# A change to a kernel

A Trainium2 kernel in Tile. Each change is traced through the code before it is run; then its result is given, and at the end why.

## The inputs

From the reference program:

~~~python
D_MODEL = 1024
BATCH = 1
SEQ = 512
DEPTH = 1
D_RNN = 1344
RNN_BLOCKS = 16
RNN_BLOCK_W = D_RNN // RNN_BLOCKS
RNN_CONV_W = 4
LRU_C = 8.0
N_HEADS = 16
N_KV = 4
HEAD_DIM = 64
GROUP = N_HEADS // N_KV
CMP_LEN = 32
CMP_STRIDE = 16
CMP_HIDDEN = 128
SEL_LEN = 64
N_SELECT = 16
WINDOW = 512
Q_BLOCK = 64
D_FF = 3 * D_MODEL
FFN_CONV_W = 3
EPS = 1e-6
NEG = -1e30
FORCE = 1e6
kernel_name = 'hybrid_rglru_nsa_convffn'
_drawn_inputs = setup_inputs
def setup_inputs(seed: int = 0) -> dict:
    key = jax.random.key(seed)
    k = jax.random.split(key, 28)
    def nrm(kk, shape, scale):
        return jax.random.normal(kk, shape, jnp.float32) * scale
    d, hd = D_MODEL, HEAD_DIM
    n_in = 2 * D_RNN + N_HEADS * hd + 6 * N_KV * hd + 3 * N_HEADS + 2 * d
    u = jax.random.uniform(k[9], (D_RNN,), jnp.float32, 0.9, 0.999)
    sg = u ** (1.0 / LRU_C)
    lam = jnp.log(sg) - jnp.log1p(-sg)
    return {
        'x': nrm(k[0], (BATCH, SEQ, d), 1.0),
        'norm1_g': 1.0 + nrm(k[1], (d,), 0.02),
        'w_in': nrm(k[2], (d, n_in), d ** -0.5),
        'rnn_conv_w': nrm(k[3], (RNN_CONV_W, D_RNN), RNN_CONV_W ** -0.5),
        'rnn_conv_b': nrm(k[4], (D_RNN,), 0.02),
        'rg_w_a': nrm(k[5], (RNN_BLOCKS, RNN_BLOCK_W, RNN_BLOCK_W), RNN_BLOCK_W ** -0.5),
        'rg_b_a': nrm(k[6], (D_RNN,), 0.02),
        'rg_w_x': nrm(k[7], (RNN_BLOCKS, RNN_BLOCK_W, RNN_BLOCK_W), RNN_BLOCK_W ** -0.5),
        'rg_b_x': nrm(k[8], (D_RNN,), 0.02),
        'lru_lambda': lam,
        'w_rnn_out': nrm(k[10], (D_RNN, d), D_RNN ** -0.5),
        'q_norm_g': 1.0 + nrm(k[11], (hd,), 0.02),
        'k_cmp_norm_g': 1.0 + nrm(k[12], (hd,), 0.02),
        'k_slc_norm_g': 1.0 + nrm(k[13], (hd,), 0.02),
        'k_win_norm_g': 1.0 + nrm(k[14], (hd,), 0.02),
        'cmp_pe_k': nrm(k[15], (CMP_LEN, hd), 0.1),
        'cmp_w1_k': nrm(k[16], (CMP_LEN * hd, CMP_HIDDEN), (CMP_LEN * hd) ** -0.5),
        'cmp_w2_k': nrm(k[17], (CMP_HIDDEN, hd), CMP_HIDDEN ** -0.5),
        'cmp_pe_v': nrm(k[18], (CMP_LEN, hd), 0.1),
        'cmp_w1_v': nrm(k[19], (CMP_LEN * hd, CMP_HIDDEN), (CMP_LEN * hd) ** -0.5),
        'cmp_w2_v': nrm(k[20], (CMP_HIDDEN, hd), CMP_HIDDEN ** -0.5),
        'w_attn_out': nrm(k[21], (N_HEADS * hd, d), (N_HEADS * hd) ** -0.5),
        'w_out': nrm(k[22], (d, d), d ** -0.5),
        'norm2_g': 1.0 + nrm(k[23], (d,), 0.02),
        'w_up': nrm(k[24], (d, 2 * D_FF), d ** -0.5),
        'ffn_conv_w': nrm(k[25], (FFN_CONV_W, 2 * D_FF), FFN_CONV_W ** -0.5),
        'ffn_conv_b': nrm(k[26], (2 * D_FF,), 0.02),
        'w_down': nrm(k[27], (D_FF, d), D_FF ** -0.5),
    }
def setup_inputs(seed=0):
    import zlib
    import numpy as np
    out = dict(_drawn_inputs(seed))
    spreads = {}
    factors = {'norm1_g': 6.662,
     'rg_b_a': 24.75,
     'rg_b_x': 8.0,
     'q_norm_g': 8.0,
     'k_cmp_norm_g': 50.155,
     'k_slc_norm_g': 8.0,
     'k_win_norm_g': 8.0,
     'cmp_pe_k': 8.0,
     'cmp_pe_v': 27.536,
     'norm2_g': 15.532,
     'ffn_conv_b': 15.375,
     'rnn_conv_b': 3.635}
    for name, (base, spread) in spreads.items():
        noise = np.random.default_rng([zlib.crc32(name.encode()), seed]).standard_normal(out[name].shape)
        drawn = base * np.exp(spread * noise) if base else spread * noise
        out[name] = jnp.asarray(drawn.astype(out[name].dtype))
    for name, factor in factors.items():
        out[name] = (out[name] * factor).astype(out[name].dtype)
    return out
~~~

## The kernel

This version passes the check below. Parts that the changes do not touch are left out, as marked.

~~~python
from contextlib import ExitStack, nullcontext
import numpy as np
import concourse.bass as bass
import concourse.tile as tile
from concourse import mybir
F32 = mybir.dt.float32
F32R = mybir.dt.float32r
I32 = mybir.dt.int32
AF = mybir.ActivationFunctionType
ALU = mybir.AluOpType
AX = mybir.AxisListType
PSUM = bass.MemoryType.PSUM
S = 512
D = 1024
D_RNN = 1344
D_FF = 3072
CH = 126
NCH = 11
NEG = -8e30
EPS = 1e-6
KO = D // 128
FC = D_FF // 128
P_G1, P_G2, P_KS, P_KW, P_KC, P_QG = 0, 8, 16, 17, 18, 19
P_CW, P_CB, P_BA, P_BX, P_LAM = 20, 64, 75, 86, 97
P_FW, P_FB = 108, 252
NP_ = 300
C_ID, C_ONE, C_MASK, C_CM, C_C01, C_BO, C_RM, C_HL = 0, 128, 256, 768, 896, 1024, 1026, 1030
NC_ = 1032
FILLS = [("q", 2), ("q", 3), ("qn", 1), ("k", 1), ("mga", 0), ("mga", 1), ("q", 4), ("q", 5), ("kf", 2), ("qn", 2),
         ("v", 1), ("mga", 2), ("q", 6), ("mga", 3), ("q", 7), ("qn", 3)]
FILLS += [("mga", 4), ("kf", 3)] + [("mga", c) for c in range(5, 8)] + [("mgr", c) for c in range(8)]
FILL_RATE = 1.8
PRO = 5
FILL_MORE = {(0, 0): 2, (0, 1): 1.5, (1, 5): 0.8, (4, 0): 0.8, (4, 1): 1.5, (4, 2): 1.2, (4, 3): 0.5, (7, 3): 1, (8, 0): 2, (12, 1): 2, (15, 1): 1}
FILL_CP = 1.2
LAG = 2
STEPS = (1, 1, 2, 2, 0, 0)
CMP_AT, CSTEP = 3, 4
MS_L0, MS_L, KL1, KL2, QN_L = 4, 3, 12, 14, 6
MS1, RT1, SQ_W = 3, 8, 4
VP0 = (2, 2)
HPRI = 200
WARM = 9
DVE_LO = (("q", 0), ("w1v", 0))
NPL = 6
DLAST = 2
SUM_AT, SUM_RATE = 20, ((43, 1.0), (66, 2.4), (82, 16.0), (116, 2.0), (999, 3.0))
WLEAD = 2
EARLY = "mmSSSmmSSmmm"
RNN_STEPS = ("rx0 rx1 rx2 rx3 rg0 rx4 rx5 rg1 scan0 rgate0 rgate1 rg2 rgate2 rgate3 rx6 gelu0 rx7 rgate4 rgate5 rg3 "
             "scan1 rx8 rx9 rgate6 rx10 rgate7 gelu1 rgate8 rg4 rg5 scan2 rgate9 gelu2")
RNN_STEPS = [(s.rstrip("0123456789"), int(s.lstrip("abcdefghijklmnopqrstuvwxyz"))) for s in RNN_STEPS.split()]
MERGE = ("roa0 roa1 roa2 rob0 a0 a1 roa3 b0 b1 roa4 rob1 a2 b2 roa5 a3 b3 roa6 rob2 a4 b4 a5 b5 roa7 rob3 "
# ... lines 54 to 78 left out
PLAN = weight_plan()
WIDX = {(n, c): i for i, (n, c, _) in enumerate(PLAN)}
def drain(g):
    while True:
        try:
            next(g)
        except StopIteration as e:
            return e.value
def rows(c):
    return min(CH, D_RNN - CH * c)
class Kern:
    def __init__(self, tc, nc, a, out):
        self.tc, self.nc, self.a, self.out = tc, nc, a, out
        self.wpos = 0
        self.wpri = 0
        self.pool_lo = False
        self.wready = {}
        self.sum_steps = self.sums()
        self.sum_at = SUM_AT
        self.sum_done = NPL - 1
        self.rp2 = None
    def wtiles(self, rp=None, one=True):
        one = one and rp is not None
        raw = (rp or self.wp).tile([128, 1024], F32, name="wraw", bufs=1 if one else 2)
        hi = self.wp.tile([128, 1024], F32R, name="whi", bufs=3)
        lo = self.wp.tile([128, 1024], F32R, name="wlo", bufs=3)
        return raw, hi, lo
    def _wprep(self, i, rp=None, pri=None):
        nc = self.nc
        name, c, n = PLAN[i]
        more = self.rp2 if rp is None and i % 2 else None
        if name == "w2":
            raw = self.ea.tile([128, n], F32, name="w2r")
            hi, lo = (self.wp.tile([128, 1024], F32R, name=t, bufs=3) for t in ("whi", "wlo"))
        else:
            raw, hi, lo = self.wtiles(rp or more, more is None)
        w = self.a["w"][i, :, :n]
        if name in ("u1", "u2", "u3"):
            while self.sum_done < c:
                next(self.sum_steps)
            s = lambda n: self.ws[c][32 * n:32 * n + 32].rearrange("r (p x) -> (r p) x", p=4)
            q = {"u1": ((0, 512, w[:, 0:512]), (512, 1024, s(3))),
                 "u2": ((0, 512, s(0)), (512, 1024, s(1))),
                 "u3": ((0, 512, s(2)), (512, 1024, w[:, 512:1024]))}[name]
        else:
            q = ((0, n, w),)
        for o, e, src in q:
            dma = nc.sync.dma_start(raw[:, o:e], src)
        while self.sum_at <= i:
            with self.tc.issue_after(dma.ins):
                next(self.sum_steps, None)
            self.sum_at += next(r for n, r in SUM_RATE if self.sum_at < n)
        with self.tc.high_priority(self.wpri if pri is None else pri):
            self.last_hi = nc.scalar.copy(hi[:, :n], raw[:, :n])
            if self.pool_lo and (name, c) not in DVE_LO:
                for o in range(0, n, 256):
                    e = slice(o, min(o + 256, n))
                    nc.gpsimd.tensor_sub(lo[:, e], raw[:, e], hi[:, e].bitcast(F32))
            else:
                e = 512 if name == "rob" else n
                nc.vector.tensor_sub(lo[:, :e], raw[:, :e], hi[:, :e].bitcast(F32))
        if name == "rob":
            r = rows(NCH - 1)
            b = lambda x: x[:r, 512:].rearrange("p (m b c) -> p m b c", m=2, b=2)[:, :, 1]
            with self.tc.high_priority(HPRI):
                nc.vector.tensor_sub(b(hi), b(raw), b(hi).bitcast(F32))
        if name == "rg" and n == 1024:
            x = hi[:, 512:]
            with self.tc.high_priority(HPRI):
                nc.scalar.activation(x, x.bitcast(F32), AF.Copy, scale=self.cc[:, C_HL:C_HL + 1])
                nc.vector.scalar_tensor_tensor(x, lo[:, 512:].bitcast(F32), self.cc[:, C_HL + 1:C_HL + 2],
                                               x.bitcast(F32), ALU.mult, ALU.add)
        self.wready[(name, c)] = (hi, lo)
    def w(self, name, c, ahead=1):
        i = WIDX[(name, c)]
        while self.wpos <= min(i + ahead, len(PLAN) - 1):
            self._wprep(self.wpos)
            self.wpos += 1
        return self.wready.pop((name, c))
    def mm3(self, ps, wt, cols, rhs, first, last, rows=128):
        nc = self.nc
        wh, wl = (w[:rows, cols] for w in wt)
        xh, xl = (x[:rows] for x in rhs)
        nc.tensor.matmul(ps, wh, xh, start=first, stop=False)
        nc.tensor.matmul(ps, wh, xl, start=False, stop=False)
        nc.tensor.matmul(ps, wl, xh, start=False, stop=last)
    def proj_g(self, name, c):
        wt = self.w(name, c)
        ps = self.mmps()
        for k in range(KO):
            self.mm3(ps, wt, slice(128 * k, 128 * k + 128), (self.xh[:, k], self.xl[:, k]), k == 0, k == KO - 1)
            yield
        return ps
    def mmps(self):
        if self.early is None:
            return self.ps.tile([128, S], F32, name="mm", bufs=self.mmb)
        tag = EARLY[self.early]
        self.early += 1
        return self.ps.tile([128, S], F32, name="em", tag={"m": "mm", "S": "S"}[tag], bufs={"m": 2, "S": 3}[tag])
    def proj(self, name, c):
        return drain(self.proj_g(name, c))
    def split(self, hi, lo, src):
        self.nc.scalar.copy(hi, src)
        self.nc.vector.tensor_sub(lo, src, hi.bitcast(F32))
    def rsqrt(self, y, m, t):
        v = self.nc.vector
        v.tensor_scalar(y.bitcast(I32), m.bitcast(I32), -0.5, 1597463007.0, op0=ALU.mult, op1=ALU.add)
        v.tensor_mul(t, y, y)
        v.tensor_mul(t, t, m)
        v.scalar_tensor_tensor(t, t, -10.0 / 3, t, ALU.add, ALU.mult)
        v.scalar_tensor_tensor(y, t, 5.0, y, ALU.add, ALU.mult)
        v.tensor_mul(t, y, y)
        v.scalar_tensor_tensor(t, t, -0.5 * (3.0 / 8) ** 3, m, ALU.mult, ALU.mult)
        v.scalar_tensor_tensor(y, t, 1.5 * 3.0 / 8, y, ALU.add, ALU.mult)
    def norm_in(self, k, x, gcol):
        nc = self.nc
        g = self.pp[:, gcol + k:gcol + k + 1]
        nc.scalar.activation(self.xh[:, k], x, AF.Copy, scale=g)
        return nc.vector.scalar_tensor_tensor(self.xl[:, k], x, g, self.xh[:, k].bitcast(F32), ALU.mult, ALU.subtract)
    def norm_sq(self, k, x, pool):
        nc = self.nc
        if k == 0:
            self.sqa = pool.tile([128, S], F32, name="sqa")
            nc.scalar.activation(self.sqa, x, AF.Square)
        else:
            sq = pool.tile([128, S], F32, name="sq", bufs=2)
            nc.scalar.activation(sq, x, AF.Square)
            nc.gpsimd.tensor_tensor(self.sqa, self.sqa, sq, ALU.add)
    def build(self):
        tc, nc, a = self.tc, self.nc, self.a
        tp = lambda name, **kw: tc.tile_pool(name=name, bufs=1, reuse_waits="tile", **kw)
        L = ExitStack()
        with L:
            L.enter_context(tp("rpad", side="right")).tile([128, 56], F32, name="rpad")
# ... lines 213 to 215 left out
            drp = self.drp = L.enter_context(tc.tile_pool(name="drp", bufs=1, space=bass.MemoryType.DRAM))
            self.mg = {}
            for n in ("mga", "mgr"):
                for c in range(8):
                    self.mg[n, c] = drp.tile([128, S], F32, name=f"{n}{c}")
            self.pp = self.cst.tile([128, NP_], F32, name="pp")
            self.cc = self.cst.tile([128, NC_], F32, name="cc")
            self.ones = self.cst.tile([128, 128], F32R, name="ones")
            self.rstd = self.cst.tile([128, S], F32, name="rstd")
            self.rstdt = self.cst.tile([128, 4], F32, name="rstdt")
            nc.scalar.dma_start(self.pp[:, P_G1:P_G1 + KO], a["pp"][:, P_G1:P_G1 + KO])
            self.ident = self.cc[:, C_ID:C_ID + 128]
            self.xh = xp.tile([128, KO, S], F32R, name="xh")
            self.xl = xp.tile([128, KO, S], F32R, name="xl")
            R2 = ExitStack()
            with R2:
                with tp("at") as self.at, ExitStack() as at_ps, tc.manual_schedule(engines={mybir.EngineType.PE}):
# ... lines 233 to 235 left out
                    with tp("ea1", side="right") as self.ea:
                        pss = self.norm1()
                    with tp("ea2", side="right") as self.ea:
                        self.before_heads(pss)
                    self.early = None
                    otp = R2.enter_context(tp("otp", side="right"))
                    self.ot = otp.tile([128, KO, S], F32, name="ot")
# ... lines 243 to 252 left out
                self.ma = mgp.tile([128, KO, S], F32, name="ma")
                PB = ExitStack()
# ... lines 255 to 258 left out
            with tp("hgp", side="right") as self.hgp:
                self.hgh, self.hgl = {}, {}
                self.wpri = HPRI
                with tp("rnn") as self.rn:
                    self.rnn()
                self.wpri = 0
                with tp("mrg") as self.mr:
                    self.mh = self.mr.tile([128, KO, S], F32R, name="mh")
                    self.ml = self.mr.tile([128, KO, S], F32R, name="ml")
                    self.merge()
                    self.xn = mgp.tile([128, KO, S], F32, name="xn", tag="ma")
# ... lines 270 to 273 left out
    def run(self, g):
        while True:
            try:
                next(g)
            except StopIteration as e:
                return e.value
            self.tick()
    def norm1(self):
# ... lines 282 to 285 left out
        x = at.tile([128, KO, S], F32, name="x")
        msp = self.ps.tile([128, S], F32, name="msp", tag="O", bufs=1)
        warm = self.ea.tile([128, S], F32R, name="warm")
        nc.vector.memset(warm.bitcast(F32), 0.0)
        wt = [self.wtiles(), self.wtiles()]
        n = 256
        c = [slice(n * j, n * j + n) for j in range(4)]
        for j in range(4):
            for i in range(2):
                nc.sync.dma_start(wt[i][0][:, c[j]], a["w"][i, :, c[j]])
                nc.sync.dma_start(x[:, 2 * j + i], a["x"][:, 2 * j + i])
        nc.sync.dma_start(self.pp[:, KO:], a["pp"][:, KO:])
        for _ in range(WARM):
            nc.tensor.matmul(msp, warm[:, 0:128], warm, start=True, stop=True)
        nc.vector.memset(self.ones.bitcast(F32), 1.0)
        pss = [self.mmps() for _ in range(2)]
        for j in range(4):
            for i in range(2):
                k = 2 * j + i
                raw, hi, lo = wt[i]
                self.split(hi[:, c[j]], lo[:, c[j]], raw[:, c[j]])
                xl = self.norm_in(k, x[:, k], P_G1)
                if i == 1:
                    for kk in (k - 1, k):
                        for ps, w in zip(pss, wt):
                            self.mm3(ps, w[1:], slice(128 * kk, 128 * kk + 128), (self.xh[:, kk], self.xl[:, kk]),
                                     kk == 0, kk == KO - 1)
                if k == KO - 1:
                    self._wprep(2, self.ea, 20)
                    nc.sync.dma_start(self.cc, a["cc"])
        self.wpos = 3
        sqa = at.tile([128, S], F32, name="sqa")
        for k in range(KO):
            if k == SQ_W:
                self._wprep(3)
                self.wpos = 4
            sq = sqa if k == 0 else at.tile([128, S], F32, name="sq", bufs=3)
            with self.tc.issue_after(self.last_hi.ins):
                nc.scalar.activation(sq, x[:, k], AF.Square)
            if k:
                with self.tc.issue_after(xl.ins):
                    nc.vector.tensor_tensor(sqa, sqa, sq, ALU.add)
        self.rstd2t = self.cst.tile([128, 4], F32, name="rstd2t")
        e = at.tile([128, 4, 128], F32, name="rse")
        def token_rstd():
            ms = msp[:, 0:8].rearrange("p (t c) -> p t c", t=4)
            for t in range(4):
                nc.tensor.matmul(ms[:, t], sqa[:, 128 * t:128 * t + 128], self.cc[:, C_ONE:C_ONE + 2],
                                 start=True, stop=True)
            m = at.tile([128, 4], F32, name="rsm")
            w = at.tile([128, 4], F32, name="rsw")
            with self.tc.high_priority(HPRI):
                nc.vector.tensor_scalar(m, ms[:, :, 0], 1.0 / D, EPS, op0=ALU.mult, op1=ALU.add)
                self.rsqrt(self.rstdt, m, w)
                nc.scalar.copy(e, self.rstdt.rearrange("p (t o) -> p t o", o=1).to_broadcast([128, 4, 128]))
            nc.vector.scalar_tensor_tensor(self.rstd2t, self.rstdt, 1.0 / 64, self.rstdt, ALU.mult, ALU.mult)
        def row_rstd():
            pt = self.ps.tile([128, S], F32, name="T", bufs=2)
            for t in range(4):
                nc.tensor.transpose(pt[:, 128 * t:128 * t + 128], e[:, t], self.ident)
            with self.tc.high_priority(HPRI):
                nc.scalar.copy(self.rstd, pt)
        self.later(KO + MS1, token_rstd)
        self.later(KO + RT1, row_rstd)
        for c in range(2):
            pss.append(self.run(self.proj_g("vc", c)))
        return pss
    def before_heads(self, pss):
        nc, at = self.nc, self.at
        self.gkq = self.cst.tile([128, 3], F32, name="gkq")
        nc.vector.tensor_scalar(self.gkq, self.pp[:, P_KS:P_KS + 3], self.pp[:, P_QG:P_QG + 1], None, op0=ALU.mult)
        self.G = at.tile([128, 4, 48], F32, name="G")
        self.kfull, self.kraw, self.qs, self.rq, self.V, self.qms = {}, {}, {}, {}, {}, {}
        self.compress_in("k", pss[:2])
        self.compress_in("v", pss[2:])
# ... lines 361 to 364 left out
        for g in range(2):
            for x in range(2):
                self.later(1, lambda g=g, x=x: self.k_fin(g, x))
        self.run(self.compress_hid("v"))
        self.run(self.q_proj(1))
        self.later(4, lambda: self.q_norm(0))
        v = self.v_pair0()
        c = self.compress_out()
# ... lines 373 to 377 left out
        self.run(v)
    def later(self, n, f, short=False):
        self.queue.append([n, f, short])
    def tick(self):
        for e in self.queue:
            e[0] -= 1
        self.due(0 if self.gather else len(self.queue))
    def due(self, n):
        while self.queue and self.queue[0][0] <= 0 and (n or not self.queue[0][2]):
            n -= self.queue[0][2]
            self.queue.pop(0)[1]()
    def short_ps(self, shape):
        tag, n = ("S", 3) if self.gather else ("T", 2)
        return self.ps.tile(shape, F32, name="sp", tag=tag, bufs=n)
# ... lines 392 to 395 left out
        def fill(n):
            due[0] += n
            while due[0] >= 1:
                due[0] -= 1
                next(fills, None)
                self.tick()
        S0 = self.scores(0)
        for _ in range(6):
# ... lines 404 to 412 left out
        def mid():
            self.due(1)
            next(cs, None)
# ... lines 416 to 433 left out
    def fills(self):
        nc = self.nc
        for kind, c in FILLS:
# ... lines 437 to 447 left out
            else:
                ps = yield from self.proj_g(kind, c)
                g = self.mgo.tile([128, S], F32, name="mgo", bufs=2)
                if kind == "mga":
                    nc.scalar.copy(g, ps)
                else:
                    nc.vector.tensor_mul(g, ps, self.rstd)
                nc.sync.dma_start(self.mg[kind, c], g)
    def compress_in(self, kind, pss):
        nc, at = self.nc, self.ea
        f = at.tile([128, 4, 8, 35], F32, name="cf", bufs=1)
        nc.sync.dma_start(f[:, :, :, 32:35], self.a["pe" + kind])
        for c in range(2):
            ps = pss[c]
            pv = ps.rearrange("p (q m s) -> p s m q", q=32, m=8, s=2)
            rv = self.rstd.rearrange("p (q m s) -> p s m q", q=32, m=8, s=2)
            for g in range(2):
                for par in range(2):
                    o = slice(64 * par, 64 * par + 64)
                    i = slice(64 * g, 64 * g + 64)
                    nc.vector.tensor_tensor(f[o, 2 * c + g, :, 0:32], pv[i, par], rv[i, par], ALU.mult)
        ch = at.tile([128, 2, 4, 8, 35], F32R, name="ch" + kind, tag="ch", bufs=2)
        flat = lambda t: t.rearrange("p g m q -> p (g m q)")
        setattr(self, "ch" + kind, ch)
        def rest():
            with nullcontext() if kind == "k" else self.tc.issue_after(self.last_sq.ins):
                nc.scalar.copy(flat(ch[:, 0]), flat(f))
            nc.vector.tensor_sub(flat(ch[:, 1]), flat(f), flat(ch[:, 0]).bitcast(F32))
        if kind == "k":
            rest()
        else:
            self.later(2 * KO + 1, rest)
    def compress_hid(self, kind):
        nc, at = self.nc, self.ea
        ch = getattr(self, "ch" + kind)
        ps = self.mmps()[:, 0:272].rearrange("p (s g i) -> p s g i", s=2, g=4)
        for m in range(16):
            if m % 8 == 0:
                wh, wl = self.w("w1" + kind, m // 8)
            col = slice(128 * (m % 8), 128 * (m % 8) + 128)
            q = m // 8
            nc.tensor.matmul(ps.rearrange("p s g i -> p (s g) i"), wh[:, col],
                             ch[:, :, :, m % 8, q:q + 34].rearrange("p s g i -> p (s g) i"),
                             start=(m == 0), stop=False)
            nc.tensor.matmul(ps[:, 0], wl[:, col], ch[:, 0, :, m % 8, q:q + 34],
                             start=False, stop=(m == 15))
            if m % 3 == 2:
                yield
        t = at.tile([128, 4, 34], F32, name="ct", bufs=2)
        nc.scalar.copy(t, ps[:, 1])
        nc.vector.tensor_add(t, t, ps[:, 0])
        b = at.tile([128, 1], F32, name="cb", bufs=2)
        nc.vector.tensor_copy(b, t[:, 0, 32:33])
        hid = at.tile([128, 4, 32], F32, name="hid" + kind)
        nc.scalar.activation(hid, t[:, :, 0:32], AF.Gelu_apprx_tanh, bias=b)
        if kind == "k":
            self.hk = at.tile([128, 2, 128], F32R, name="hk")
            self.split(self.hk[:, 0], self.hk[:, 1], hid.rearrange("p g i -> p (g i)"))
        else:
            self.hv = [at.tile([128, 4, 4, 32], F32R, name=n) for n in ("hv", "hvl")]
            h4 = hid.rearrange("p g (o i) -> p g o i", o=1).to_broadcast([128, 4, 4, 32])
            with self.tc.high_priority(HPRI):
                nc.scalar.copy(self.hv[0], h4)
                nc.vector.tensor_sub(self.hv[1], h4, self.hv[0].bitcast(F32))
    def compress_out(self):
# ... lines 513 to 515 left out
        ps = self.mmps()[:, 0:256].rearrange("p (g d) -> p g d", g=4)
# ... lines 517 to 522 left out
        self.vc2 = keep.tile([128, 2, 4, 64], F32R, name="vc2")
        self.split(self.vc2[:, 0], self.vc2[:, 1], ps)
        yield
        ps = self.mmps()[:, 0:128]
        self.mm3(ps, (w2h, w2l), slice(0, 128), (hk[:, 0], hk[:, 1]), True, True)
        kc = at.tile([128, 128], F32, name="kcn")
        k2 = at.tile([128, 128], F32, name="kc2")
        y = at.tile([128, 128], F32, name="kcy")
        t = at.tile([128, 128], F32, name="kct")
        nc.scalar.copy(kc, ps)
        nc.scalar.activation(k2, ps, AF.Square)
        self.kcs = keep.tile([128, 4, 2, 32], F32R, name="kcs")
        def rest():
            ms = self.ps.tile([128, 128], F32, name="T", bufs=2)
            nc.tensor.matmul(ms, self.cc[:, C_ONE:C_ONE + 128], k2, start=True, stop=True)
            nc.vector.tensor_scalar(k2, ms, 1.0 / 128, EPS, op0=ALU.mult, op1=ALU.add)
            self.rsqrt(y, k2, t)
            nc.vector.scalar_tensor_tensor(kc, kc, self.gkq[:, 2:3], y, ALU.mult, ALU.mult)
            kv = kc.rearrange("p (g i) -> p g i", g=4)
            self.split(self.kcs[:, :, 0], self.kcs[:, :, 1], kv)
        self.later(2, rest)
    def head_ms(self, ps, dst):
        nc, at = self.nc, self.at
        sq = at.tile([128, S], F32, name="hsq", tag="scr", bufs=2)
        with self.tc.high_priority(HPRI):
            self.last_sq = nc.scalar.activation(sq, ps, AF.Square)
        def rest():
            ms = self.short_ps([128, 4, 2])
            for t in range(4):
                nc.tensor.matmul(ms[:, t], sq[:, 128 * t:128 * t + 128], self.cc[:, C_BO:C_BO + 2], start=True, stop=True)
            nc.vector.tensor_copy(dst, ms)
        self.later(self.ms_l, rest, True)
    def head_rms(self, dst, msb, n, post):
        nc, at = self.nc, self.at
        bc = lambda t: t.rearrange("p (t o) -> p t o", o=1).to_broadcast([128, 4, n])
        y = at.tile([128, 4, n], F32, name="rmy", bufs=2)
        t = at.tile([128, 4, n], F32, name="rmt", bufs=2)
        nc.vector.tensor_tensor(msb, msb, bc(self.rstd2t), ALU.mult)
        nc.vector.tensor_scalar(msb, msb, EPS, None, op0=ALU.add)
        self.rsqrt(y, msb, t)
        nc.vector.scalar_tensor_tensor(dst, y, post, bc(self.rstdt), ALU.mult, ALU.mult)
    def k_pair(self, p):
        nc, at = self.nc, self.at
        raws = []
        msb = at.tile([128, 4, 4], F32, name="kms", bufs=2)
        for x, name in enumerate(("ks", "kw")):
            ps = yield from self.proj_g(name, p)
            raw = at.tile([128, S], F32, name="kraw", bufs=2)
            self.head_ms(ps, msb[:, :, 2 * x:2 * x + 2])
            nc.scalar.copy(raw, ps)
            raws.append(raw)
        rk = at.tile([128, 4, 4], F32, name="rk", bufs=2)
        def scale(x):
            pb = self.short_ps([128, S])
            for t in range(4):
                nc.tensor.transpose(pb[:, 128 * t:128 * t + 128], es[x][:, t].rearrange("p g o -> p (g o)"), self.ident)
            nc.vector.scalar_tensor_tensor(raws[x], raws[x], self.gkq[:, x:x + 1], pb, ALU.mult, ALU.mult)
        def chain():
            self.head_rms(rk, msb, 4, 1.0)
            expand(0)
        def expand(x):
            es[x] = at.tile([128, 4, 2, 64], F32, name="rke", tag="scr", bufs=2)
            for t in range(4):
                nc.scalar.copy(es[x][:, t], rk[:, t, 2 * x:2 * x + 2].rearrange("p (g o) -> p g o", o=1)
                                      .to_broadcast([128, 2, 64]))
        es = {}
        self.later(4, chain)
        self.later(KL1, lambda: scale(0), True)
        self.later(KL1, lambda: expand(1))
        self.later(KL2, lambda: scale(1), True)
        self.kraw[p] = raws
    def k_fin(self, g, x):
        nc, at = self.nc, self.at
        if x == 0:
            self.kfull[g] = tuple(at.tile([128, 2, S], F32R, name=n, bufs=2) for n in ("kh", "kl"))
# ... lines 598 to 600 left out
        o = slice(64 - i.start, 128 - i.start)
        with self.tc.issue_after(self.last_exp.ins) if g == 3 else nullcontext():
            nc.scalar.copy(kh[i, x], raw[i])
            nc.vector.tensor_sub(kl[i, x], raw[i], kh[i, x].bitcast(F32))
            nc.scalar.copy(kh[o, x], kh[i, x].bitcast(F32))
            nc.vector.tensor_copy(kl[o, x], kl[i, x].bitcast(F32))
    def q_proj(self, c):
        nc, at = self.nc, self.at
        ps = yield from self.proj_g("q", c)
        if c % 2 == 0:
            self.qms[c // 2] = at.tile([128, 4, 4], F32, name="qms", bufs=2)
        self.head_ms(ps, self.qms[c // 2][:, :, 2 * (c % 2):2 * (c % 2) + 2])
        for g in range(2):
            q = at.tile([128, S], F32R, name="qs", bufs=8)
            i = slice(64 * g, 64 * g + 64)
            o = slice(64 - 64 * g, 128 - 64 * g)
            nc.scalar.copy(q[i], ps[i])
            nc.vector.tensor_sub(q[o], ps[i], q[i].bitcast(F32))
            self.qs[2 * c + g] = q
    def q_norm(self, g):
        rq = self.at.tile([128, 4, 4], F32, name="rq", bufs=2)
        self.head_rms(rq, self.qms[g], 4, 0.125)
        self.rq[g] = rq
    def v_pair0(self):
        nc, at = self.nc, self.at
        n, kk = 304, 3
        pss = [self.ps.tile([128, n], F32, name="v0", tag=t, bufs=b) for t, b in (("S", 3), ("S", 3), ("O", 1), ("S", 3))]
        for k in range(KO):
            if k % kk == 0:
                wh, wl = self.w("v0", k // kk)
            col = slice(n * (k % kk), n * (k % kk) + n)
            for ts in ((range(4),) if k % kk == 0 else (range(2), range(2, 4))):
                for x, w in ((self.xh, wh), (self.xl, wh), (self.xh, wl)):
                    for t in ts:
                        nc.tensor.matmul(pss[t], x[:, k, 128 * t:128 * t + 128], w[:, col], start=(k == 0 and x is self.xh and w is wh),
                                         stop=(k == KO - 1 and w is wl))
                yield
# ... lines 638 to 648 left out
    def v_split(self, p, t, ps):
        nc = self.nc
        rs = self.rstdt[:, t:t + 1]
        v = self.at.tile([128, 4, 128], F32R, name="v", bufs=8)
        pv = ps[:, 0:256].rearrange("p (a d) -> p a d", a=4)
        nc.scalar.activation(v[:, :, 0:64], pv, AF.Copy, scale=rs)
        nc.vector.scalar_tensor_tensor(v[:, :, 64:128], pv, rs, v[:, :, 0:64].bitcast(F32), ALU.mult, ALU.subtract)
        self.V[(p, t)] = v
    def v_pair(self, p):
        nc, at = self.nc, self.at
        n, kk = 256, 4
        ws = [self.w(f"v{p}", j, ahead=0) for j in range(2)]
        for t in range(4):
            ps = self.ps.tile([128, n], F32, name="mm", bufs=self.mmb)
# ... lines 663 to 672 left out
    def cmp_scores(self, g):
        nc, at = self.nc, self.at
        s = self.hd.tile([128, 4, 4, 32], F32, name="cs", bufs=1)
        lo = self.hd.tile([128, 4, 4, 32], F32, name="cl", bufs=1)
        for r2 in range(2):
            ps = self.ps.tile([128, 2, 4, 64], F32, name="S", bufs=3)
# ... lines 679 to 690 left out
        m = self.hd.tile([128, 16], F32, name="cmx", bufs=2)
        nc.vector.tensor_reduce(m, s3, axis=AX.X, op=ALU.max)
        b16 = lambda t: t.rearrange("p (a o) -> p a o", o=1).to_broadcast([128, 16, 32])
        rqt = self.hd.tile([128, 4, 4], F32, name="rqt", bufs=2)
# ... lines 695 to 698 left out
        sm = self.hd.tile([128, 16], F32, name="csm", bufs=2)
# ... lines 700 to 704 left out
        p = self.hd.tile([128, 4, 4, 32], F32, name="cl", bufs=1)
# ... lines 706 to 708 left out
    def cmp_probs(self, g):
        nc, at = self.nc, self.at
        p = self.cp
        T = self.ps.tile([128, S], F32, name="T", bufs=2)
        for t in range(4):
            nc.tensor.transpose(T[:, 128 * t:128 * t + 128], p[:, t].rearrange("p r i -> p (r i)"), self.ident)
        self.pc = [self.hd.tile([128, S], F32R, name=f"cp{r}", bufs=1) for r in range(2)]
# ... lines 716 to 721 left out
        self.vcp = self.hd.tile([128, 2, 128], F32R, name="vcp", bufs=1)
# ... lines 723 to 725 left out
    def scores(self, h):
# ... lines 727 to 732 left out
        mx = self.hd.tile([128, 2, 4], F32, name="mx", bufs=2)
        sm = self.hd.tile([128, 2, 4], F32, name="sm", bufs=2)
        bs = self.hd.tile([128, 2, 4], F32, name="bs", bufs=2)
        s = {}
        for i, xs in ((0, (0, 1)), (1, (0, 1)), (2, (0,)), (3, (0,)), (2, (1,)), (3, (1,))):
# ... lines 738 to 740 left out
            ps = self.ps.tile([128, len(xs), n], F32, name="S", bufs=3)
            nc.tensor.matmul(ps, qt, kh[:, xs[0]:xs[-1] + 1, 0:n], start=True, stop=False)
            nc.tensor.matmul(ps, qt, kl[:, xs[0]:xs[-1] + 1, 0:n], start=False, stop=True)
            for x in xs:
                s[i, x] = self.hd.tile([128, n], F32, name=f"s{i}", bufs=4)
# ... lines 746 to 760 left out
    def attend(self, h, s, mid):
        nc, at = self.nc, self.at
        g, p = h // 4, h // 8
        if h == 0:
            self.hd.tile([128, 48], F32, name="hpad")
        O = self.ps.tile([128, S], F32, name="O", bufs=1)
        first = [True]
        def pv(lhsT, rhs, q0, last=False):
            for n, r in enumerate(rhs):
                nc.tensor.matmul(O[:, q0:S], lhsT, r, start=first[0], stop=(last and n == len(rhs) - 1))
                first[0] = False
        pend = []
        for bank in ([(0, 0)], [(0, 1), (0, 3)], [(1, 1), (1, 3)], [(1, 0)], [(0, 2), (1, 2)]):
            T = self.ps.tile([128, S], F32, name="T", bufs=2)
# ... lines 775 to 779 left out
            th = self.hd.tile([128, S], F32R, name="pth", bufs=5)
            tl = self.hd.tile([128, S], F32R, name="ptl", bufs=5)
# ... lines 782 to 803 left out
        t = at.tile([128, S], F32, name="olo", tag="scr", bufs=2)
        nc.scalar.copy(t[0:64], O[64:128])
        nc.vector.tensor_tensor(self.ot[o, h // 2], O[0:64], t[0:64], ALU.add)
    def out_split(self, otl):
        self.oh = otl.tile([128, KO, S], F32R, name="oh")
        self.ol = otl.tile([128, KO, S], F32R, name="ol")
        for k in range(KO):
            self.split(self.oh[:, k], self.ol[:, k], self.ot[:, k])
    def renorm(self, k):
        nc = self.nc
        x = self.xr.tile([128, S], F32, name="xr", bufs=2)
        nc.sync.dma_start(x, self.a["x"][:, k])
        nc.vector.tensor_mul(x, x, self.rstd)
        self.norm_in(k, x, P_G1)
    def attn_out(self):
# ... lines 819 to 824 left out
        for m in range(8):
            wt = self.w("ao", m)
            ps = self.ps.tile([128, S], F32, name="mm", bufs=self.mmb)
# ... lines 828 to 833 left out
            if m == 3:
                with self.tc.issue_after(ins):
                    self.c8 = self.lru_c8()
                    self.npw = self.cst.tile([128, 3 * FC + 8], F32, name="npw")
# ... lines 838 to 841 left out
    def tab(self, *args, **kw):
        with self.tc.issue_after(self.last_tab.ins):
            self.last_tab = self.nc.scalar.activation(*args, **kw)
    def lru_exp(self):
        lam = self.pp[:, P_LAM:P_LAM + NCH]
        self.lt = self.cst.tile([128, NCH], F32, name="lt")
        self.ly = self.cst.tile([128, NCH], F32, name="ly")
        self.nc.vector.tensor_scalar(self.lt, lam, -1.0, None, op0=ALU.mult)
        self.nc.vector.tensor_tensor(self.lt, self.lt, lam, ALU.max)
        self.tab(self.ly, self.lt, AF.Exp, scale=-1.0)
    def lru_c8(self):
        nc = self.nc
        lam = self.pp[:, P_LAM:P_LAM + NCH]
        c8 = self.cst.tile([128, NCH], F32, name="c8")
        t, y = self.lt, self.ly
        s = self.cst.tile([128, NCH], F32, name="ls")
# ... lines 858 to 871 left out
    def rnn(self):
# ... lines 873 to 876 left out
        gs = {NCH - 1: self.hgp.tile([128, S], F32, name="g", tag=f"l{NCH - 1}")}
        def rx(c):
            ps = self.proj("rx", c)
            u = rn.tile([128, S + 32], F32, name="u", bufs=2)[:, 0:S + 3]
# ... lines 881 to 884 left out
            xc = rn.tile([128, S], F32, name="xc", bufs=6)
# ... lines 886 to 888 left out
            xch = rn.tile([128, S], F32R, name="xch", bufs=5)
            xcl = rn.tile([128, S], F32R, name="xcl", bufs=5)
            self.split(xch, xcl, xc)
            if (c ^ 1) < NCH:
                st[c ^ 1] = rn.tile([128, S], F32R, name="st", bufs=4)
# ... lines 894 to 897 left out
        def gates(t, xs):
# ... lines 899 to 902 left out
            for o in range(n)[::-1]:
                for gi in range(2):
                    pss[o, gi] = self.ps.tile([128, S], F32, name="mm", bufs=self.mmb)
                    b = gi * n + o
                    self.mm3(pss[o, gi], wt, slice(128 * b, 128 * b + 128), xs[o][1:], True, n == 1, rows(2 * t + o))
            for o in range(n)[::-1]:
# ... lines 909 to 914 left out
                r = rn.tile([128, S], F32, name="r", bufs=6)
                iv = self.hgp.tile([128, S], F32, name="iv", tag=f"h{c}")
# ... lines 917 to 921 left out
        def scan(batch):
            av = {}
            for c, r, iv in batch:
                av[c] = rn.tile([128, S], F32, name="a", bufs=4)
                self.tab(av[c], r, AF.Exp, scale=c8[:, c:c + 1])
                self.tab(r, r, AF.Tanh, scale=c8[:, c:c + 1])
                tm = rn.tile([128, S], F32, name="tm", bufs=2)
# ... lines 929 to 935 left out
        def rgate(c):
            ps = self.proj("rgate", c)
            gs[c] = self.hgp.tile([128, S], F32, name="g", tag=f"l{c}")
            if c < 8:
                self.last_g = nc.scalar.copy(gs[c], ps)
            else:
                with self.tc.high_priority(HPRI):
                    self.last_g = nc.vector.tensor_copy(gs[c], ps)
            o = 64 + 2 * c
            nc.gpsimd.dma_start(gs[NCH - 1][o:o + 2], gs[c][126:])
        def gelu(cs):
            for c in cs:
                n = rows(c)
                self.tab(gs[c][:n], gs[c][:n], AF.Gelu_apprx_tanh)
                hg = rn.tile([128, S], F32, name="hg", bufs=2)
                nc.vector.tensor_mul(hg[:n], gs[c][:n], hc[c][:n])
                self.hgh[c] = self.hgp.tile([128, S], F32R, name="hgh", tag=f"h{c}")
                self.hgl[c] = self.hgp.tile([128, S], F32R, name="hgl", tag=f"l{c}")
                self.split(self.hgh[c][:n], self.hgl[c][:n], hg[:n])
                if c == NCH - 1:
                    self.hgb = self.hgp.tile([128, S], F32R, name="hgb")
# ... lines 957 to 972 left out
    def merge(self):
        nc, mr = self.nc, self.mr
        sg, ps = {}, {}
        def part(m, w, cs):
            for i, c in enumerate(cs):
                self.mm3(ps[m], w, slice(128 * i, 128 * i + 128), (self.hgh[c], self.hgl[c]), c == 0, False, CH)
        def early(m):
            sg[m] = mr.tile([128, S], F32, name="sg", bufs=5)
            nc.sync.dma_start(sg[m], self.mg["mgr", m])
            w = self.w("roa", m)
            self.tab(sg[m], sg[m], AF.Sigmoid)
            ps[m] = self.ps.tile([128, S], F32, name="mm", bufs=self.mmb)
            part(m, w, range(8))
# ... lines 986 to 1003 left out
    def w_out(self):
        nc, mr = self.nc, self.mr
        for m in range(8):
            wt = self.w("wo", m)
            ps = self.ps.tile([128, S], F32, name="mm", bufs=self.mmb)
            for k in range(KO):
                self.mm3(ps, wt, slice(128 * k, 128 * k + 128), (self.mh[:, k], self.ml[:, k]), k == 0, k == KO - 1)
            xr = mr.tile([128, S], F32, name="xr", bufs=2)
# ... lines 1012 to 1020 left out
        ps = [self.proj("up", 0)]
        ms = self.ps.tile([128, S], F32, name="misc")[:, 0:8].rearrange("p (t c) -> p t c", t=4)
# ... lines 1023 to 1025 left out
        small = lambda n: mr.tile([128, 4], F32, name=n)
        m, y, w = small("rsm"), small("rsy"), small("rsw")
        e = mr.tile([128, 4, 128], F32, name="rse")
# ... lines 1029 to 1033 left out
        with self.tc.high_priority(HPRI):
            pt = self.ps.tile([128, S], F32, name="mm", bufs=self.mmb)
# ... lines 1036 to 1040 left out
    def sums(self):
        nc, a = self.nc, self.a
        self.ws = {}
        def first(j, h):
            if h == 0:
                self.ws[j] = self.drp.tile([128, 2048], F32, name=f"ws{j}")
            o = slice(64 * h, 64 * h + 64)
            nc.sync.dma_start(self.ws[j][o], a["wi"][j, o])
        def add(j, o, src):
            nc.gpsimd.dma_start(self.ws[j][o], src, accum_op=ALU.add, max_dma_last_dim=8192)
# ... lines 1051 to 1064 left out
    def ffn(self):
# ... lines 1066 to 1068 left out
        f = [ff.tile([128, 8, S], F32, name="f0")]
        fs = lambda j: f[j // 8][:, j % 8]
        npw = self.npw
        def conv(src, c, neg=False):
            tap = lambda j: npw[:, j * FC + c - FC:j * FC + c - FC + 1] if neg else pc(P_FW, j * nu + c)
            y = ff.tile([128, S], F32, name="y", bufs=4)
            nc.scalar.activation(y, src, AF.Identity, bias=pc(P_FB, c), scale=tap(2))
            for j in (1, 0):
                n = 2 - j
                nc.vector.scalar_tensor_tensor(y[:, n:], src[:, 0:S - n], tap(j), y[:, n:], ALU.mult, ALU.add)
            return y
        def plain(c):
            ps = self.up0.pop(0) if self.up0 else self.proj("up", c)
            nc.vector.tensor_mul(ps, ps, self.rstd)
            return conv(ps, c)
        def gated(j, yg, yv):
            nc.gpsimd.tensor_mul(fs(j), yg, yv)
        SB = {}
        ff.tile([128, 8], F32, name="opad")
        def op(name, src):
            SB[name] = [ff.tile([128, 4, 256], F32R, name=name + h) for h in ("h", "l")]
            self.split(*SB[name], src)
        def prep(x, tmp):
# ... lines 1092 to 1097 left out
            t = lambda: tmp.tile([128, 4, 256], F32, name="t", bufs=3)
# ... lines 1099 to 1119 left out
        def prod(ps, w, o, name, start=False):
            for k in range(4):
                c = slice(o + 128 * k, o + 128 * k + 128)
                xh, xl = (x[:, k] for x in SB[name])
                nc.tensor.matmul(ps, w[0][:, c], xh, start=start and k == 0, stop=False, skip_group_check=True)
                nc.tensor.matmul(ps, w[0][:, c], xl, start=False, stop=False, skip_group_check=True)
                nc.tensor.matmul(ps, w[1][:, c], xh, start=False, stop=(k == 3), skip_group_check=True)
        def seed(j):
            r0 = self.ps.tile([128, S], F32, name="mm", bufs=self.mmb)
            r1 = self.ps.tile([128, S], F32, name="mm", bufs=self.mmb)
# ... lines 1130 to 1136 left out
            with self.tc.high_priority(HPRI):
                ad = ff.tile([128, S], F32, name="ad", bufs=2)
                ac = ff.tile([128, 256], F32, name="ac", bufs=2)
# ... lines 1140 to 1145 left out
        def rest(j, r0, r1):
            w = self.w("u3", j, WLEAD)
            prod(r0[:, 256:512], w, 0, "b22")
            prod(r0[:, 0:256], w, 512, "b21")
            w = self.w("u4", j, WLEAD)
            prod(r1[:, 0:256], w, 0, "t4")
            yg = conv(r0, j)
            nc.scalar.activation(yg, yg, AF.Gelu_apprx_tanh)
            gated(j, yg, conv(r1, FC + j, True))
        with self.tc.tile_pool(name="xt", bufs=1, reuse_waits="tile") as xt:
            x = xt.tile([128, KO, S], F32, name="xs")
# ... lines 1157 to 1165 left out
        f += [self.xp.tile([128, 8, S], F32, name="f" + t, tag=t) for t in ("xh", "xl")]
        ff.tile([128, 56], F32, name="fpad")
        with self.tc.tile_pool(name="fd", bufs=1, reuse_waits="tile") as fd:
# ... lines 1169 to 1175 left out
    def down(self, fd, fs):
        nc = self.nc
        ps = [self.ps.tile([128, S], F32, name="mm", bufs=self.mmb) for _ in range(7)]
        ps.append(self.ps.tile([128, S], F32, name="misc"))
        ops = {}
        def get(k):
            w = self.w("dn", k, 2 if k < 2 else 1)
            h, l = (fd.tile([128, S], F32R, name=n, bufs=4) for n in ("fh", "fl"))
            nc.scalar.copy(h, fs(k))
            with self.tc.issue_after(self.last_sum.ins):
                nc.vector.tensor_sub(l, fs(k), h.bitcast(F32))
            ops[k] = (w, (h, l))
        def mm(m, k, c=slice(0, S)):
            w, x = ops[k]
            self.mm3(ps[m][:, c], w, slice(128 * m, 128 * m + 128), [t[:, c] for t in x], k == 0, k == FC - 1 and c.stop == S)
        get(0)
        get(1)
        for ms in (range(0, 4), range(4, 8)):
# ... lines 1194 to 1202 left out
        for m in range(8):
            o = self.ff.tile([128, S], F32, name="y", bufs=4)
# ... lines 1205 to 1211 left out
def lay_out(i):
# ... lines 1213 to 1220 left out
    def kmaj(w):
        return w.reshape(-1, 128, w.shape[1]).transpose(1, 0, 2)
# ... lines 1223 to 1226 left out
    def gate_block(w, co, ci):
        z = np.zeros((128, 128), f)
        for n in range(16):
            a0, a1 = max(84 * n, chans[ci].start), min(84 * n + 84, chans[ci].stop)
            b0, b1 = max(84 * n, chans[co].start), min(84 * n + 84, chans[co].stop)
            if a0 < a1 and b0 < b1:
                z[a0 - chans[ci].start:a1 - chans[ci].start, b0 - chans[co].start:b1 - chans[co].start] = \
                    w[n, a0 - 84 * n:a1 - 84 * n, b0 - 84 * n:b1 - 84 * n]
        return z
    def up(c):
        return kmaj(np.asarray(i["w_up"])[:, 128 * c:128 * c + 128])
    W = np.zeros((len(PLAN), 128, 1024), f)
# ... lines 1239 to 1301 left out
    pp = np.zeros((128, NP_), f)
    pp[:, P_G1:P_G1 + 8] = np.asarray(i["norm1_g"]).reshape(8, 128).T
    pp[:, P_G2:P_G2 + 8] = np.asarray(i["norm2_g"]).reshape(8, 128).T
    for col, n in ((P_KS, "k_slc_norm_g"), (P_KW, "k_win_norm_g"), (P_KC, "k_cmp_norm_g"), (P_QG, "q_norm_g")):
        pp[:, col] = np.tile(np.asarray(i[n]), 2)
# ... lines 1307 to 1333 left out
    def pe_pad(pe):
        p = np.asarray(pe).reshape(2, 8, 2, 64).transpose(2, 3, 1, 0).reshape(128, 1, 8, 2)
        z = np.zeros((128, 4, 8, 3), f)
        z[..., :2] = p
        return z
# ... lines 1339 to 1342 left out
def kernel(**inputs):
# ... lines 1344 to 1347 left out
    aps = {k: nc.dram_tensor("in_" + k, v.shape, mybir.dt.from_np(v.dtype), kind="ExternalInput").ap()
           for k, v in arrays.items()}
    out = nc.dram_tensor("out_0", (128, KO, S), F32, kind="ExternalOutput").ap()
# ... lines 1351 to 1356 left out
~~~

## The check

Each version is built for the chip and then run in the instruction-level simulator with its race detector on. The run must end, and the outputs must be finite and agree with the reference within bounds. A version can fail by a data race, a semaphore race, a deadlock, NaN or inf, wrong values, a read of memory that it has not written, or a refusal by the build. The simulator fills memory that was never written with NaN and refuses most reads of bytes that still belong to an earlier tile. Tile gives a tile its slot at its first write; tiles of one tag take their slots in the order in which the code first writes them, while other ready work may be reordered; a deadlock over slots is found when the kernel is built.

## Change 1, to the kernel above

~~~diff
--- before.py
+++ after.py
@@ -37,10 +37,9 @@
 STEPS = (1, 1, 2, 2, 0, 0)
 CMP_AT, CSTEP = 3, 4
 MS_L0, MS_L, KL1, KL2, QN_L = 4, 3, 12, 14, 6
-MS1, RT1, SQ_W = 3, 8, 4
+MS1, RT1, SQ_W = 3, 9, 4
 VP0 = (2, 2)
 HPRI = 200
-WARM = 9
 DVE_LO = (("q", 0), ("w1v", 0))
 NPL = 6
 DLAST = 2
@@ -223,7 +222,7 @@
             self.ones = self.cst.tile([128, 128], F32R, name="ones")
             self.rstd = self.cst.tile([128, S], F32, name="rstd")
             self.rstdt = self.cst.tile([128, 4], F32, name="rstdt")
-            nc.scalar.dma_start(self.pp[:, P_G1:P_G1 + KO], a["pp"][:, P_G1:P_G1 + KO])
+            nc.scalar.dma_start(self.pp, a["pp"])
             self.ident = self.cc[:, C_ID:C_ID + 128]
             self.xh = xp.tile([128, KO, S], F32R, name="xh")
             self.xl = xp.tile([128, KO, S], F32R, name="xl")
@@ -294,8 +293,7 @@
             for i in range(2):
                 nc.sync.dma_start(wt[i][0][:, c[j]], a["w"][i, :, c[j]])
                 nc.sync.dma_start(x[:, 2 * j + i], a["x"][:, 2 * j + i])
-        nc.sync.dma_start(self.pp[:, KO:], a["pp"][:, KO:])
-        for _ in range(WARM):
+        for _ in range(10):
             nc.tensor.matmul(msp, warm[:, 0:128], warm, start=True, stop=True)
         nc.vector.memset(self.ones.bitcast(F32), 1.0)
         pss = [self.mmps() for _ in range(2)]
@@ -307,9 +305,11 @@
                 xl = self.norm_in(k, x[:, k], P_G1)
                 if i == 1:
                     for kk in (k - 1, k):
-                        for ps, w in zip(pss, wt):
-                            self.mm3(ps, w[1:], slice(128 * kk, 128 * kk + 128), (self.xh[:, kk], self.xl[:, kk]),
-                                     kk == 0, kk == KO - 1)
+                        o = slice(128 * kk, 128 * kk + 128)
+                        for n, (x2, y) in enumerate(((1, self.xh), (1, self.xl), (2, self.xh))):
+                            for ps, w in zip(pss, wt):
+                                nc.tensor.matmul(ps, w[x2][:, o], y[:, kk], start=(kk + n == 0),
+                                                 stop=(kk == KO - 1 and n == 2))
                 if k == KO - 1:
                     self._wprep(2, self.ea, 20)
                     nc.sync.dma_start(self.cc, a["cc"])
@@ -356,8 +356,8 @@
         nc.vector.tensor_scalar(self.gkq, self.pp[:, P_KS:P_KS + 3], self.pp[:, P_QG:P_QG + 1], None, op0=ALU.mult)
         self.G = at.tile([128, 4, 48], F32, name="G")
         self.kfull, self.kraw, self.qs, self.rq, self.V, self.qms = {}, {}, {}, {}, {}, {}
-        self.compress_in("k", pss[:2])
-        self.compress_in("v", pss[2:])
+        self.later(1, lambda: self.compress_in("k", pss[:2]))
+        self.later(1, lambda: self.compress_in("v", pss[2:]))
         self.run(self.k_pair(0))
         self.pool_lo = True
         self.run(self.compress_hid("k"))
@@ -499,7 +499,8 @@
         b = at.tile([128, 1], F32, name="cb", bufs=2)
         nc.vector.tensor_copy(b, t[:, 0, 32:33])
         hid = at.tile([128, 4, 32], F32, name="hid" + kind)
-        nc.scalar.activation(hid, t[:, :, 0:32], AF.Gelu_apprx_tanh, bias=b)
+        with self.tc.issue_after(self.last_rke.ins) if kind == "k" else nullcontext():
+            nc.scalar.activation(hid, t[:, :, 0:32], AF.Gelu_apprx_tanh, bias=b)
         if kind == "k":
             self.hk = at.tile([128, 2, 128], F32R, name="hk")
             self.split(self.hk[:, 0], self.hk[:, 1], hid.rearrange("p g i -> p (g i)"))
@@ -550,7 +551,8 @@
             ms = self.short_ps([128, 4, 2])
             for t in range(4):
                 nc.tensor.matmul(ms[:, t], sq[:, 128 * t:128 * t + 128], self.cc[:, C_BO:C_BO + 2], start=True, stop=True)
-            nc.vector.tensor_copy(dst, ms)
+            with self.tc.high_priority(HPRI):
+                nc.vector.tensor_copy(dst, ms)
         self.later(self.ms_l, rest, True)
     def head_rms(self, dst, msb, n, post):
         nc, at = self.nc, self.at
@@ -582,9 +584,8 @@
             expand(0)
         def expand(x):
             es[x] = at.tile([128, 4, 2, 64], F32, name="rke", tag="scr", bufs=2)
-            for t in range(4):
-                nc.scalar.copy(es[x][:, t], rk[:, t, 2 * x:2 * x + 2].rearrange("p (g o) -> p g o", o=1)
-                                      .to_broadcast([128, 2, 64]))
+            self.last_rke = nc.scalar.copy(es[x], rk[:, :, 2 * x:2 * x + 2].rearrange("p t (g o) -> p t g o", o=1)
+                                           .to_broadcast([128, 4, 2, 64]))
         es = {}
         self.later(4, chain)
         self.later(KL1, lambda: scale(0), True)
~~~

### Trace

1. The diff, in order.
   - `RT1` goes from 8 to 9 and `WARM` is deleted. Its printed use becomes `range(10)` matmuls into `msp` (tag O).
   - `self.pp` is filled by one `nc.scalar.dma_start` instead of two DMAs.
   - The norm1 matmuls alternate between `pss[0]` and `pss[1]`.
   - Both `compress_in` calls move into `later(1, ...)`. They touch `self.rstd`, `pss`, and tiles cf and ch of `self.ea`.
   - `hid` for "k" is issued after a new attribute, `last_rke`.
   - The `dst` copy in `head_ms` gets high priority.
   - `expand` becomes one four-dimensional ACT copy into `es[x]` (tag scr).

2. `WARM`. The loop that named it now says 10, and no other printed line uses the name. Each warm matmul has start=True and stop=True on `msp`, and `token_rstd` later opens its own groups there with start=True. The extra trip therefore leaves nothing in the result.

3. The `pp` DMA. `self.pp` is [128, 300], and `pp = np.zeros((128, NP_), f)` is the same shape. The full-tile form is the one used by `nc.sync.dma_start(self.cc, a["cc"])`. Its readers are `norm_in` (columns 0..7) and `gkq` (16..19). All come after this single write in the trace, and Tile adds the semaphores. The removed DMA carried no other data dependency.

4. Norm1 matmuls: are the operands and flags the same? `wt[i]` is (raw, hi, lo), so `w[1]` is hi and `w[2]` is lo.
   - First trip, kk=0, n=0: hi by xh with start=True, once for each ps.
   - Next, n=1: hi by xl with start=False. Then n=2: lo by xh.
   - Middle, kk=4: no start and no stop.
   - Last, kk=7, n=2: stop=True.

   These are the three products of `mm3`. The two groups are open at once, so could one `first_mm` clear the other's bits? The Trainium skill's PSUM page says the clearing reaches the whole 2 KiB bank on the written quadrants. Each ps is [128, 512] F32, a full bank of its own (tag mm, two slots), so neither clears the other.

   The loop rebinds `n`, which was 256. The list `c` was already built from it, and no later printed norm1 line reads it. `x`, `xl` and `e` keep their names.

5. Ticks up to `row_rstd`. `self.run(self.proj_g("vc", c))` yields KO=8 times for each of two chunks, which gives 16 ticks. `token_rstd` has 8+3=11 and runs at tick 11. `row_rstd` had 16 and ran on the last tick of norm1. It now has 17, so one remains when norm1 returns. Does `compress_in` then read `self.rstd` before it is written?

   The two lambdas are appended with 1, behind `row_rstd`. The first tick of `k_pair(0)` brings all three to 0. `due` pops from the head only: `row_rstd`, then compress k, then compress v. `nc.scalar.copy(self.rstd, pt)` is therefore traced before `rv` is read, and Tile orders the pair.

6. `row_rstd` also reads `e`, made by `at.tile([128, 4, 128], F32, name="rse")` in norm1. Is `at` the pool `self.ea`, which is "ea1" there? If so, the transposes at tick 17 are traced after "ea1" closes and "ea2" opens. The line that binds `at` is among 282 to 285, left out. Norm1 writes `self.ea.tile` for `warm` but `at.tile` for `e`, which may point at a different pool but does not settle it.

   Supposing ea1: the first printed tiles of ea2 are cf and ch in `compress_in`, traced after the transposes. A tile's release depends on all its accessors. A cf write laid over `e` would then wait for transposes that need only ks matmuls at k=0 and `e` itself, so no cycle appears. Whether the builder accepts a late access to a closed pool's tile is not shown. This stays open.

7. PSUM slots after the move. EARLY is "mmSSSmm...": `pss` takes m, m, S, S and ks takes the third S, so ks starts without waiting. kw takes the first m at its own start, after tick 24; `compress_in` k was traced at tick 17. `compress_hid("k")` takes the second m, also read at tick 17. `pt` takes a T slot. No slot waits on a reader traced after it.

8. `compress_in` under the later call. `self.ea` is still ea2 and `pss` is captured by the lambda. `chk` is set at tick 17, before `compress_hid("k")` asks for it, which is after tick 32. cf has one buffer: k's `rest()` runs at once, so its readers precede v's first write. v's rest is appended at tick 17 with 17 and fires at 34 instead of 33. By then `last_sq` exists, set by `head_ms` after tick 24.

9. `last_rke`: is it set before `compress_hid("k")` reads it? `k_pair` ends after tick 32, appending the kw rest with `self.ms_l` and `chain` with 4. `compress_hid` yields at m=2, 5, 8, 11, 14, which are ticks 33 to 37, and the activation is traced after 37.
   - At 34: v's rest pops, then the ks rest that it held back.
   - At 36: the kw rest (with `MS_L0`=4), then `chain`, whose `expand(0)` sets `last_rke`.

   The margin is one tick. It assumes `self.ms_l` is at most 5 (both constants, 4 and 3, fit) and that `gather` is false here; its setting is left out.

10. Can `hid` waiting for `rke` close a cycle? The first `rke` needs `head_rms`, the two `ms` matmul sets (ticks 34 and 36) and a scr slot. The slot is that of ks's hsq, last read by the matmuls of tick 34. On the hand-scheduled PE these precede the m=15 matmuls. None needs `hid`.

    `expand(1)` at tick 44 takes kw's hsq slot, read at 36. `scale(0)`, ahead of it at 44, reads es0, so a later scr tile can follow.

11. The operand of `expand`. `rk[:, :, 2x:2x+2]` is [128, 4, 2], rearranged to [128, 4, 2, 1] and broadcast to [128, 4, 2, 64]. The output is the same shape: partitions plus three free dimensions. x=0 reads columns 0..1 and x=1 reads 2..3, as the four copies did. The new priority on the `dst` copy alters order only among ready work.

12. Weighing. The products, flags, shapes and tick order hold on printed lines. The riskiest new access is the read of `self.rstd` by the deferred `compress_in`, closed by head-only popping in `due`. `last_rke` is closed by tick 36 against 37. What remains is the pool of `e`, which no printed line decides. The forecast is a pass, with that pool as the main doubt.

Verdict before the run: it passes the check (chance of passing: 68 in 100).

### Result

The version passed the check. It also gave the right result on a Trainium2 chip.

## Why change 1 passed

A near version read memory that it had not written, or went out of bounds:

~~~text
RuntimeError: Attempt to read data for sbuf tensor rstd_89 (id: 9) accessed memory that's uninitialized
~~~

From that version to this one:

~~~diff
--- before.py
+++ after.py
@@ -357,6 +357,6 @@
         self.G = at.tile([128, 4, 48], F32, name="G")
         self.kfull, self.kraw, self.qs, self.rq, self.V, self.qms = {}, {}, {}, {}, {}, {}
-        self.compress_in("k", pss[:2])
-        self.compress_in("v", pss[2:])
+        self.later(1, lambda: self.compress_in("k", pss[:2]))
+        self.later(1, lambda: self.compress_in("v", pss[2:]))
         self.run(self.k_pair(0))
         self.pool_lo = True
~~~

The place that could most easily have broken is the first read of `self.rstd`. With `RT1` at 9, `row_rstd` is queued with 8+9=17, while the two `self.run(self.proj_g("vc", c))` calls give 16 ticks. It is therefore still queued when norm1 returns, and `nc.scalar.copy(self.rstd, pt)` has not been traced.

In the near version `self.compress_in("k", pss[:2])` runs directly at that point. Its `nc.vector.tensor_tensor(..., rv[i, par], ALU.mult)` reads `rstd` with no earlier write in the program, so Tile has nothing to order it after. The message names exactly that tensor: "sbuf tensor rstd_89 ... uninitialized".

This version queues both calls with `self.later(1, ...)`. At the first tick of `k_pair(0)`, the 17th, all three entries reach 0, and `self.queue.pop(0)[1]()` takes them from the head: `row_rstd` first, then k, then v. The write is traced before the reads, and Tile adds the wait. In the kernel before the change `RT1` was 8, so `row_rstd` ran on tick 16, inside norm1, and the direct call was safe.

The deciding rule, that an SBUF read's dependency is tracked only on a write already traced, comes from the code's order and the message.

The trace in hindsight. The forecast was right. Step 5 decided it: 16 ticks against 17, and popping from the head. The near version's message confirms the danger that step named. Step 3 lists too few readers of `self.pp`: among others, `lru_exp` and `lru_c8` also read its `P_LAM` columns, but all later than the write, so its conclusion holds.

Step 6 stayed open on the left-out binding of `at`; the pass settles that the late transposes reading `e` are accepted in this version, without showing which pool holds it. Step 9 assumed values for `self.ms_l` and `gather`, whose settings are left out. The pass shows only that `last_rke` existed when it was read; the one-tick margin itself is not run. The left-out end of `before_heads` was not traced.

To carry over. When a change delays a queued write by even one tick, recount the ticks before each reader of that tile, and check that any reader left outside the queue is moved behind the write.
